# A change to a kernel

A Trainium2 kernel in Tile. Each change is traced through the code before it is run; then its result is given, and at the end why.

## The inputs

From the reference program:

~~~python
D_MODEL = 1024
BATCH = 1
SEQ = 256
DEPTH = 2
GRID_W = 64
CTX_LEN = 256
HEAD_DIM = 64
ATTN_SCALE = HEAD_DIM ** -0.5
CONV_A_CH = D_MODEL // 2
CONV_A_WIDTH = 31
CONV_B_CH = D_MODEL // 2
CONV_B_WIDTH = 3
CONV_SPLITS = [CONV_A_CH, 2 * CONV_A_CH, 2 * CONV_A_CH + CONV_B_CH, 2 * CONV_A_CH + 2 * CONV_B_CH]
CONV_IN_COLS = 2 * CONV_A_CH + 3 * CONV_B_CH
CONV_OUT_ROWS = CONV_A_CH + CONV_B_CH
GQA_Q_HEADS = (D_MODEL // 2) // HEAD_DIM
GQA_KV_HEADS = GQA_Q_HEADS // 4
NA_HEADS = (D_MODEL // 2) // HEAD_DIM
NA_WIN_ROWS = 8
NA_WIN_COLS = 16
Q_BLOCK = 128
ROPE_THETA = 10000.0
ROPE_AXIS_DIM = HEAD_DIM // 2
Q_COLS_C = GQA_Q_HEADS * HEAD_DIM
KV_COLS_C = GQA_KV_HEADS * HEAD_DIM
COLS_D = NA_HEADS * HEAD_DIM
ATTN_SPLITS = [Q_COLS_C, Q_COLS_C + KV_COLS_C, Q_COLS_C + 2 * KV_COLS_C,
               Q_COLS_C + 2 * KV_COLS_C + COLS_D, Q_COLS_C + 2 * KV_COLS_C + 2 * COLS_D]
ATTN_IN_COLS = Q_COLS_C + 2 * KV_COLS_C + 3 * COLS_D
N_GROUPS = 4
DEPTH_2 = 1
def setup_inputs(seed=0):
    out = dict(first_inputs(seed))
    for name, value in second_inputs(seed + 1).items():
        if name != "x":
            out[name + "_2"] = value
    return out
def setup_inputs(seed=0):
    import zlib
    import numpy as np
    out = dict(_drawn_inputs(seed))
    spreads = {}
    factors = {'ctx': 5.836,
     'ada_b': 4.859,
     'conv_a_dw_b': 8.0,
     'conv_a_ln_g': 8.0,
     'conv_a_ln_b': 8.0,
     'q_norm_g': 8.0,
     'k_norm_g': 8.0,
     'na_rel_bias': 8.0,
     'router_b1': 8.0,
     'router_b2': 8.0,
     'b_mod_2': 5.639,
     'norm1_g_2': 6.861,
     'ssm_a_re_2': 64.0,
     'ssm_a_im_2': 64.0,
     'ssm_log_dt_2': 64.0,
     'ssm_b_re_2': 64.0,
     'ssm_b_im_2': 64.0,
     'ssm_c_re_2': 64.0,
     'ssm_c_im_2': 64.0,
     'b_ssm_glu_2': 47.168,
     'kv_norm_g_2': 8.0,
     'idx_k_norm_g_2': 8.0,
     'norm2_g_2': 3.901}
    for name, (base, spread) in spreads.items():
        noise = np.random.default_rng([zlib.crc32(name.encode()), seed]).standard_normal(out[name].shape)
        drawn = base * np.exp(spread * noise) if base else spread * noise
        out[name] = jnp.asarray(drawn.astype(out[name].dtype))
    for name, factor in factors.items():
        out[name] = (out[name] * factor).astype(out[name].dtype)
    return out
~~~

## The kernel

This version passes the check below. Parts that the changes do not touch are left out, as marked.

~~~python
from collections import deque
from contextlib import ExitStack
import numpy as np
import concourse.bass as bass
import concourse.tile as tile
from concourse import mybir
F32 = mybir.dt.float32
F32R = mybir.dt.float32r
I32 = mybir.dt.int32
U32 = mybir.dt.uint32
AF = mybir.ActivationFunctionType
OP = mybir.AluOpType
# ... lines 13 to 15 left out
P = 128
D = 1024
S = 256
NE = 32
# ... lines 20 to 24 left out
EXTRA = (2, 1)
def constants():
    n = np.arange(P)
    parts = {}
# ... lines 29 to 61 left out
class Kernel:
    def __init__(self, ctx, tc, I, out, dbg=None):
# ... lines 64 to 66 left out
        self.cp = ctx.enter_context(tc.tile_pool(name="const", bufs=1))
        self.ring = ctx.enter_context(tc.tile_pool(name="ring", bufs=1))
# ... lines 69 to 72 left out
        self.queue = deque()
        self.deferred = []
        self.bg = []
        self.fillers = deque()
        self.held = None
# ... lines 78 to 80 left out
    def build_stream(self):
        I = self.I
        st = []
        def pk(w, c0, n):
            return w.rearrange("(p k) n -> p k n", p=P)[:, :, c0:c0 + n]
        def kp(w, c0, n):
            return w.rearrange("(k p) n -> p k n", p=P)[:, :, c0:c0 + n]
        def mod(w, sec, halves=(0, 1)):
            for s in sec:
                for h in halves:
                    st.append(("mod", pk(w, s * D + h * 512, 512)))
        ada = [I["ada_w"][0], I["ada_w"][1]]
        wm = I["w_mod_2"][0]
        mod(ada[0], [0, 1])
        cw = I["conv_w_in"][0]
        for s, m in ((1, []), (0, []), (3, [2]), (4, [3]), (2, [4])):
            st.append(("conv", pk(cw, s * 512, 512)))
            mod(ada[0], m)
        st.append(("convo", kp(I["conv_w_out"][0], 0, 512)))
        mod(ada[0], [5], [0])
        st.append(("convo", kp(I["conv_w_out"][0], 512, 512)))
        mod(ada[0], [5], [1])
        mod(ada[1], [0])
        def experts(l):
            for e in range(NE):
                st.append(("gate", I["expert_w_gate"][l][e].rearrange("(p k) n -> p k n", p=P)))
                st.append(("up", I["expert_w_up"][l][e].rearrange("(p k) n -> p k n", p=P)))
                st.append(("down", I["expert_w_down"][l][e].rearrange("(p k) n -> p k n", p=P)))
            for j in range(EXTRA[l]):
                for kind in ("gate", "up", "down"):
                    st.append((kind, (l, j)))
        experts(0)
        mod(ada[1], [1, 2, 3])
        aw = I["attn_w_in"][0]
        for c0, n in ((512, 256), (0, 512), (1280, 512), (1792, 512), (768, 512)):
            st.append(("attn", pk(aw, c0, n)))
        mod(ada[1], [4])
        for h in range(2):
# ... lines 119 to 140 stand in the diff
            st.append(("ffu", pk(I["w_ffn_up_2"][0], j * 512, n)))
            wd = I["w_ffn_down_2"][0]
            st.append(("ffd", wd[j * 512:j * 512 + n, :].rearrange("(k p) n -> p k n", p=P)))
        self.st = st
        self.st_loaded = {}
        self.st_next = 0
        self.st_emit = 0
        self.st_slot = {}
        self.st_free = deque(range(NRING))
        self.st_queue = self.nc.sync
    def st_fill(self):
# ... lines 152 to 159 stand in the diff
                v = self.gather_expert(t, kind, self.ext[l][:, j:j + 1])
            else:
                a, b = ap.shape[1], ap.shape[2]
                v = t[:, 0:a * b].rearrange("p (a b) -> p a b", a=a)
                self.st_queue.dma_start(v, ap)
            self.st_loaded[self.st_emit] = v
            self.st_emit += 1
    def gather_expert(self, t, kind, idx):
        w = self.I["expert_w_" + kind].rearrange("l e (p k) n -> (l e p) (k n)", p=P)
        self.nc.gpsimd.indirect_dma_start(out=t, out_offset=None, in_=w,
                                          in_offset=bass.IndirectOffsetOnAxis(ap=idx, axis=0))
        return t.rearrange("p (k n) -> p k n", k=4 if kind == "down" else 8)
    def w(self, kind):
        i = self.st_next
        assert self.st[i][0] == kind, (self.st[i][0], kind)
        self.st_next += 1
        return self.st_loaded.pop(i), i
    def done(self, *nums):
        self.st_free.extend(self.st_slot.pop(i) for i in nums)
        self.st_fill()
    def push(self, pre, pe):
        self.queue.append((pe, pre() if pre else None))
        while len(self.queue) > LEAD:
            self.pop()
    def pop(self):
        pe, got = self.queue.popleft()
        pe(got)
        self.step()
    def step(self):
# ... lines 189 to 192 left out
        self.tick()
    def after(self, n, f):
        self.deferred.append((n, f))
    def flush(self):
        while self.queue:
            self.pop()
        while self.deferred:
            self.step()
    def tick(self):
        for g in list(self.bg):
            if next(g, self) is self:
                self.bg.remove(g)
    def slowly(self, g, first, n):
        for _ in range(first):
            yield
        for _ in g:
            for _ in range(n):
                yield
    def drain_bg(self):
        while self.bg:
            self.tick()
# ... lines 214 to 220 left out
    def parts(self, hi, lo, x):
        self.act(hi, x, AF.Copy)
        self.tt(lo, x, hi.bitcast(F32), OP.subtract)
    def features(self, w, c0, n, xh, xl, T, post, bank=None):
        nk = w.shape[1]
        def pe(HL):
            H, L = HL
            for b in range((n + P - 1) // P):
                m = min(P, n - b * P)
                cs = slice(b * P, b * P + m)
                a = (bank or self.acc)()
                for k in range(nk):
                    self.mm(a[0:m, 0:T], H[:, k, cs], xh[:, k, 0:T], k == 0, False)
                    self.mm(a[0:m, 0:T], H[:, k, cs], xl[:, k, 0:T], False, False)
                    self.mm(a[0:m, 0:T], L[:, k, cs], xh[:, k, 0:T], False, k == nk - 1)
                post(c0 // P + b, a)
        self.push(lambda: self.split(w[:, :, c0:c0 + n]), pe)
    def tokens(self, w, num, xh, xl, tiles, post, accs=None, first=True, last=True):
        nk, n = w.shape[1], w.shape[2]
        st = accs if accs is not None else {}
        def pe(HL, k):
            H, L = HL
            for t in tiles:
                if t not in st or (accs is None and k == 0):
                    st[t] = self.acc()
                ts = slice(t * P, (t + 1) * P)
                for j in range(2):
                    s, e = first and k + j == 0, last and k + j == nk - 1
                    self.mm(st[t][:, 0:n], xh[:, k + j, ts], H[:, j], s, False)
                    self.mm(st[t][:, 0:n], xl[:, k + j, ts], H[:, j], False, False)
                    self.mm(st[t][:, 0:n], xh[:, k + j, ts], L[:, j], False, e)
                if last and k == nk - 2:
                    post(t, st[t])
            if k == nk - 2 and num is not None:
                self.done(num)
        for k in range(0, nk, 2):
            self.push(lambda k=k: self.split(w[:, k:k + 2]), lambda HL, k=k: pe(HL, k))
# ... lines 258 to 278 left out
    def act(self, out, in_, f, **kw):
        self.nc.scalar.activation(out, in_, f, **kw)
    def tt(self, out, a, b, op):
        self.nc.vector.tensor_tensor(out=out, in0=a, in1=b, op=op)
    def ts(self, out, a, s1, op0, s2=None, op1=None):
        if op1 is None:
            self.nc.vector.tensor_scalar(out=out, in0=a, scalar1=s1, scalar2=None, op0=op0)
        else:
            self.nc.vector.tensor_scalar(out=out, in0=a, scalar1=s1, scalar2=s2, op0=op0, op1=op1)
    def stt(self, out, a, s, b, op0, op1):
        self.nc.vector.scalar_tensor_tensor(out=out, in0=a, scalar=s, in1=b, op0=op0, op1=op1)
# ... lines 290 to 304 left out
    def setup(self):
        nc, I, cp = self.nc, self.I, self.cp
# ... lines 307 to 323 left out
        self.modc = cp.tile([P, 3, 6, 8, 2], F32, name="modc")
        rows = cp.tile([80, P], F32, name="rows")
# ... lines 326 to 336 left out
        self.rows = rows[0:o]
    def setup2(self):
        nc, I, cp = self.nc, self.I, self.cp
        nc.gpsimd.dma_start(self.modb[:, 2], I["b_mod_2"][0].rearrange("(s p k) -> p s k", s=6, p=P))
        self.lncol = cp.tile([P, 4, 2, 8], F32, name="lncol")
        for i, n in enumerate(("ln1_g", "ln1_b", "ln2_g", "ln2_b")):
            nc.gpsimd.dma_start(self.lncol[:, i], I[n].rearrange("l (p k) -> p l k", p=P))
        self.gcol = cp.tile([P, 2, 8], F32, name="gcol")
        nc.gpsimd.dma_start(self.gcol[:, 0], I["norm1_g_2"][0].rearrange("(p k) -> p k", p=P))
        nc.gpsimd.dma_start(self.gcol[:, 1], I["norm2_g_2"][0].rearrange("(p k) -> p k", p=P))
        self.rowt = cp.tile([P, 80], F32, name="rowt")
        self.rb = cp.tile([36, 2], F32, name="rb")
        nc.gpsimd.dma_start(self.rb[0:4], I["router_b1"].rearrange("l n -> n l"))
        nc.gpsimd.dma_start(self.rb[4:36], I["router_b2"].rearrange("l n -> n l"))
        def turn():
            pt = self.pt()
            o = self.rows.shape[0]
            self.tr(pt[:, 0:o], self.rows)
            nc.vector.tensor_copy(self.rowt[:, 0:o], pt[:, 0:o])
        return turn
    def rcol(self, name, i):
        o, n = self.roff[name]
        return self.rowt[:, o + i:o + i + 1]
    def modsec(self, m, s, nsplit=0):
        M = 2 if m == 2 else 4
        cc = self.cc2 if m == 2 else self.cc4
        box = {}
        def job(h, k):
            w, num = box["w"] if k else box.setdefault("w", self.w("mod"))
            sp = k // 2 >= 4 - nsplit
            return (lambda: self.split(w[:, k:k + 2])) if sp else None, lambda HL: pe(HL, w, num, h, k)
        def pe(HL, w, num, h, k):
            if k == 0:
                box["a"] = self.pd() if not self.held or len(self.held) < 2 else self.acc()
            a = box["a"][0:M]
            for j in range(2):
                c = cc[:, k + j]
                if HL:
                    self.mm(a, c, HL[0][:, j], k + j == 0, False)
                    self.mm(a, c, HL[1][:, j], False, k + j == 7)
                else:
# ... lines 378 to 389 stand in the diff
                yield job(h, k)
    def mods(self, m, sec, nsplit=0):
        for s in sec:
            for p in self.modsec(m, s, nsplit):
                self.push(*p)
# ... lines 395 to 403 stand in the diff
            while self.fillers:
                p = next(self.fillers[0], None)
                if p:
                    p[1](None)
                    self.step()
                    break
                self.fillers.popleft()
    def modcol(self, row, M, m, s, hs):
        pt = self.pt()
        for k in range(8):
            v = row[0:M].rearrange("m (p k) -> m k p", k=8)[:, k]
            if hs.start:
                self.mm(pt[hs, k * M:(k + 1) * M], v, self.c("ident")[0:M, 0:M], True, True)
            else:
                self.tr(pt[hs, k * M:(k + 1) * M], v)
        n = M // 2
        v = pt[hs, 0:8 * M].rearrange("p (k i) -> p k i", i=M)
        o = self.modc[hs, m, s, :, 0:n]
        for i in range(n):
            self.tt(o[:, :, i], v[:, :, i], self.modb[hs, m, s], OP.add)
# ... lines 424 to 426 left out
    def put(self, col):
        v = self.small.tile([P, 8], F32, tag="rowcol", bufs=5, name="rowcol")
        self.nc.vector.tensor_copy(v, col)
# ... lines 430 to 432 left out
    def get(self, pool, d, tag, bufs=1):
        t = pool.tile([P, D], F32, tag=tag, bufs=bufs, name=tag)
        self.nc.gpsimd.dma_start(t, d.partition_broadcast(P))
        return t
    def row(self, pool, col, tag, bufs=1):
        return self.get(pool, self.put(col), tag, bufs)
    def bcast_half(self, out, col):
        pd = self.pd()
        for k in range(4):
            self.mm(pd[:, k * P:(k + 1) * P], col[:, k:k + 1].to_broadcast([P, P]), self.c("ident"), True, True)
# ... lines 443 to 449 left out
        st = pool.tile([P, 2, 6], F32, tag="bn", bufs=2, name="bn")
# ... lines 451 to 457 left out
    def fold(self, pool, l, i, m, s_sc, s_sh, n, tag):
        G = pool.tile([P, 2, 2, 8], F32, tag=tag, bufs=1, name=tag)
# ... lines 460 to 465 left out
    def transposed(self, x, T, k, nk=8):
        pt = self.pt()
        for t in range(T):
            self.tr(pt[:, t * P:(t + 1) * P], x[:, t].rearrange("t (p k) -> t k p", k=nk)[:, k])
        return pt
# ... lines 471 to 478 left out
    def prepare(self, pool, x, T, G, xh, xl):
        v = {}
        for k in range(10):
            if k < 8:
                v[k] = pool.tile([P, T * P], F32, tag="v", bufs=3, name="v")
                self.affine(v[k], self.transposed(x, T, k), G, k, T)
            if 1 <= k < 9:
                self.act(xh[:, k - 1], v[k - 1], AF.Copy)
            if k > 1:
                self.tt(xl[:, k - 2], v.pop(k - 2), xh[:, k - 2].bitcast(F32), OP.subtract)
    def conv(self):
        nc, I, tc = self.nc, self.I, self.tc
        with ExitStack() as es:
# ... lines 492 to 495 left out
            xh = pool.tile([P, 8, 512], F32R, name="xh")
            xl = pool.tile([P, 8, 512], F32R, name="xl")
            ya = pool.tile([P, 4, 512], F32, name="ya")
            tmp = pool.tile([P, 4, 2, S], F32, name="tmp")
            es2 = ExitStack()
# ... lines 501 to 511 left out
            G = pool.tile([P, 2, 2, 8], F32, name="G")
# ... lines 513 to 516 left out
            def section(f):
                w, num = self.w("conv")
                def post(c, a):
                    f(c, a.rearrange("p (s t) -> p s t", s=2))
                    if c == 3:
                        self.done(num)
# ... lines 523 to 560 left out
            mods = (p for s in (2, 3, 4) for p in self.modsec(0, s))
# ... lines 562 to 569 left out
            self.drain_bg()
            es2.close()
            mix = es.enter_context(tc.tile_pool(name="mix", bufs=1))
            g1 = [self.row(mix, self.modc[:, 0, 2, :, i], f"g1{i}") for i in range(2)]
            w, num = self.w("convo")
# ... lines 575 to 593 left out
            for c in range(4):
                self.tt(ya[:, c], ya[:, c], rs, OP.mult)
                self.act(ya[:, c], ya[:, c], AF.Silu, scale=self.rcol("conv_a_ln_g", c),
                         bias=self.rcol("conv_a_ln_b", c))
# ... lines 598 to 602 left out
            post = self.mixed(mix, x, 4, 0, g1)
            self.tokens(w[:, 0:4], num, xh, xl, range(4), post(0), accs, False, True)
            w, num = self.w("convo")
# ... lines 606 to 611 left out
    def mixed(self, pool, x, T, l, g1):
        st = pool.tile([P, T, 2, 6], F32, name="bn")
        mv = pool.tile([P, T, 2], F32, name="mv")
        def half(h):
            def post(t, a):
                cs = slice(h * 512, (h + 1) * 512)
                u = pool.tile([P, 512], F32, tag="mo", bufs=2, name="mo")
                self.tt(u, a, g1[t // 2][:, cs], OP.mult)
                if l == 0:
                    self.stt(x[:, t, cs], x[:, t, cs], ALPHA, u, OP.mult, OP.add)
                else:
                    self.tt(x[:, t, cs], x[:, t, cs], u, OP.add)
                self.nc.vector.bn_stats(st[:, t, h], x[:, t, cs])
                if h == 1:
                    self.nc.vector.bn_aggr(mv[:, t], st[:, t])
                    if t == T - 1:
                        self.normed(pool, mv, T, lambda t: x[:, t])
# ... lines 629 to 641 left out
    def mixer_out(self, yh, yl, x, T, l, kind):
        with self.tc.tile_pool(name="mix", bufs=1) as pool:
            g1 = [self.row(pool, self.modc[:, l, 2, :, i], f"g1{i}") for i in range(T // 2)]
            self.folded(l)
            post = self.mixed(pool, x, T, l, g1)
            for h in range(2):
                w, num = self.w(kind)
                self.tokens(w, num, yh, yl, range(T), post(h))
            self.flush()
    def moe(self, l, T):
# ... lines 652 to 654 left out
        if l:
            rows = [self.put(self.lncol[:, 2 + i, l]) for i in range(2)]
        rt = {"wk": self.small.tile([P, 2, T], F32, tag=f"wk{l}", name="wk"),
              "ik": self.small.tile([P, 2, T], I32, tag=f"ik{l}", name="ik")}
        es_rw = ExitStack()
        rp = es_rw.enter_context(tc.tile_pool(name="rw", bufs=1, side="right"))
# ... lines 661 to 663 left out
        with ExitStack() as es:
            mp = es.enter_context(tc.tile_pool(name="moe", bufs=1))
# ... lines 666 to 671 left out
            self.ext[l] = mp.tile([P, 2], I32, name="rows")
            with tc.tile_pool(name="route", bufs=1) as rp:
                self.route(rp, l, T, x, hhl, rt)
            es_rw.close()
            with ExitStack() as es2:
                ep = es2.enter_context(tc.tile_pool(name="exp", bufs=1))
                self.experts(ep, l, T, Y, hhl, rt)
            with ExitStack() as es2:
                ep = es2.enter_context(tc.tile_pool(name="over", bufs=1))
                rv = nc.values_load(rt["nb"][0:1, 0:1], min_val=0, max_val=2 * T,
                                    skip_runtime_bounds_check_because="a count of blocks")
                with tc.If(rv > 0):
                    self.overflow(ep, l, T, rv, hhl, rt)
# ... lines 685 to 708 stand in the diff
                for h in range(2):
                    nc.vector.bn_stats(st[:, t, h], y0[:, h * 512:(h + 1) * 512])
                nc.vector.bn_aggr(mv[:, t], st[:, t])
            self.normed(cp, mv, T, lambda t: ys[t][0])
            if l:
# ... lines 714 to 720 stand in the diff
        i8 = pool.tile([P, 8], U32, tag="pki", name="pki")
        oh = pool.tile([P, NE], F32, tag="pko", name="pko")
        d = pool.tile([P, NE], F32, tag="pkd", name="pkd")
        base = pool.tile([P, 1], F32, tag="pkb", name="pkb")
        tm = pool.tile([P, T, NE], F32, tag="pkt", name="pkt")
# ... lines 726 to 733 left out
        self.stt(rest, oh, -float(SLOTS), rest, OP.mult, OP.add)
# ... lines 735 to 739 left out
        nc.vector.tensor_copy(rows, d[:, 0:1])
        return oh, base
    def route(self, rp, l, T, x, hhl, rt):
# ... lines 743 to 746 left out
        G = self.hG
        hT = rp.tile([P, 8, NT], F32, name="hT")
        for k in range(8):
            self.affine(hT[:, k], self.transposed(x, T, k), G, k, T)
# ... lines 751 to 754 left out
        self.act(LT, a[0:36, 0:NT], AF.Identity, bias=self.rb[:, l:l + 1])
# ... lines 756 to 766 left out
        for _ in range(2):
            self.tt(*los.pop(0), OP.subtract)
        pt = self.pt()
# ... lines 770 to 787 left out
        gi = rp.tile([P, T], F32, name="gi")
# ... lines 789 to 806 left out
        A = rp.tile([P, T, NE], F32, name="A")
# ... lines 808 to 844 left out
        self.g2rows = [self.put(self.modc[:, l, 5, :, i]) for i in range(n)]
    def blocks(self, ep, l, T, rt):
        nc = self.nc
        pr, fi = rt["pr"], rt["fi"]
        self.ts(rt["rest"], rt["cnt"], -float(SLOTS), OP.add)
        keep = ep.tile([P, 2, T], F32, name="keep")
        row = ep.tile([P, 2, T], F32, name="row")
        self.ts(keep, pr, float(SLOTS), OP.is_lt)
        self.stt(row, fi, float(SLOTS), pr, OP.mult, OP.add)
        self.tt(row, row, keep, OP.mult)
        for j in range(EXTRA[l]):
            yield
            e = ep.tile([P, 1], F32, name="e")
            _, base = self.pick(ep, l, T, rt, e, self.ext[l][:, j:j + 1], rt["px"][:, :, j])
            yield
            u = ep.tile([P, 2, T], F32, tag="u", name="u")
            v = ep.tile([P, 2, T], F32, tag="v", name="v")
            self.ts(u, pr, base, OP.subtract)
            self.ts(v, u, 0.0, OP.is_ge)
            self.stt(v, u, float(SLOTS), v, OP.is_lt, OP.mult)
            self.stt(v, fi, e, v, OP.is_equal, OP.mult)
            self.tt(keep, keep, v, OP.add)
            self.stt(u, u, float((NE + j) * SLOTS), v, OP.add, OP.mult)
            self.tt(row, row, u, OP.add)
        nbt = ep.tile([P, NE], F32, name="nbt")
        nbf = ep.tile([P, 2 * T], F32, name="nbf")
        for j in range(2 * T):
            self.ts(nbt, rt["rest"], float(j * SLOTS), OP.is_gt)
            nc.vector.tensor_reduce(out=nbf[:, j:j + 1], in_=nbt, axis=AX.X, op=OP.add)
            if j % 2:
                yield
        nc.vector.tensor_reduce(out=nbt[:, 0:1], in_=nbf, axis=AX.X, op=OP.add)
        nc.vector.tensor_copy(rt["nb"], nbt[:, 0:1])
        self.tt(rt["wk"], rt["wts"], keep, OP.mult)
        nc.vector.tensor_copy(rt["ik"], row)
# ... lines 880 to 899 left out
    def experts(self, ep, l, T, Y, hhl, rt):
# ... lines 901 to 907 left out
        NB = NE + EXTRA[l]
# ... lines 909 to 938 left out
            return [ep.tile([P, 2, 8, P], F32R, tag="xs", bufs=3, name="xs") for _ in range(2)]
        st = {}
# ... lines 941 to 955 left out
        def down(e, wd):
            hs, ls = halves(e)
# ... lines 958 to 969 left out
            w, num = wd
            jobs = []
            for h in range(2):
                cs = slice(h * 512, (h + 1) * 512)
                def end(a, h=h, cs=cs):
                    self.act(lod[hs], a[ls], AF.Copy)
                    self.tt(ysb[hs, cs], a[hs], lod[hs], OP.add)
                    if h == 1:
                        self.done(num)
                        if e % 2:
                            nc.sync.dma_start(Y[(e - 1) * SLOTS:(e + 1) * SLOTS, :], ysb)
                        elif e == NB - 1:
                            nc.sync.dma_start(Y[e * SLOTS:(e + 1) * SLOTS, :], ysb[0:SLOTS])
                jobs += gemm(f"d{h}", lambda: box["hT"], w, 4, cs, self.nsd, end)
# ... lines 984 to 988 left out
        self.push(None, lambda _: [dispatch(cur, OH, k, 4) for k in (4, 5)])
        now = cur
        self.bg += [self.slowly(self.blocks(ep, l, T, rt), 30, 1), self.slowly(self.residual(ep, l, T), 14, 1)]
        if l:
            self.bg.append(self.slowly(self.ssm_tables(), 40, 5))
        full = slice(0, 512)
        behind = None
        for e in range(NB + 1):
            q, j = divmod(e, 4)
            turn, rest = behind or (None, [])
            if e == NB:
                self.push(*turn)
                for p in rest:
                    self.push(*p)
                self.drain_bg()
                break
            hs, ls = halves(e)
            if j == 0:
                now = cur
            xs = now[j // 2][:, j % 2]
            def end_g(a, hs=hs, ls=ls):
                self.act(lo[hs], a[ls], AF.Copy)
                self.tt(g[hs], a[hs], lo[hs], OP.add)
                self.act(sg[hs], g[hs], AF.Silu)
                self.done(ng)
# ... lines 1014 to 1023 stand in the diff
                if e == 0 and i == 0:
                    self.push(None, lambda _, c=cur, o=OH: [dispatch(c, o, k, 4) for k in (6, 7)])
                if i == 1 and turn:
                    self.push(*turn)
            if j == 0 and q + 1 < nq:
                self.push(None, lambda _, q=q: st.update(OH=onehot(q + 1)))
            for p in rest:
                self.push(*p)
            if j >= 2 and q + 1 < nq:
                if j == 2:
                    cur = new_xs()
                n = min(4, NB - 4 * (q + 1))
                for k in range(4 * (j - 2), 4 * (j - 1)):
                    self.push(None, lambda _, k=k, c=cur, n=n: dispatch(c, st["OH"], k, n))
            for p in gemm("u", lambda xs=xs: xs, w, 8, full, self.nsu, end_u):
                self.push(*p)
            behind = down(e, self.w("down"))
        self.flush()
    def overflow(self, ep, l, T, rv, hhl, rt):
        nc, tc, x = self.nc, self.tc, self.x
        hs, ls = slice(0, 64), slice(64, 128)
# ... lines 1045 to 1051 left out
        rows = ep.tile([P, 1], I32, name="rows")
# ... lines 1053 to 1056 left out
        xs = ep.tile([P, 8, P], F32R, name="xs")
# ... lines 1058 to 1061 left out
        def prod(lhs, w, n, cs):
# ... lines 1063 to 1065 left out
            self.act(lo, a[ls], AF.Copy)
            return a
        with tc.For_i(0, rv, 1):
            oh, _ = self.pick(ep, l, T, rt, e, rows, px)
# ... lines 1070 to 1109 left out
    def attn(self):
        nc, I, tc = self.nc, self.I, self.tc
        x = self.x
        with ExitStack() as es:
# ... lines 1114 to 1122 left out
            with tc.tile_pool(name="attni", bufs=1) as ip:
# ... lines 1124 to 1127 left out
            with tc.tile_pool(name="attnr", bufs=1) as hp:
# ... lines 1129 to 1135 left out
            with tc.tile_pool(name="attnh", bufs=1) as hp:
# ... lines 1137 to 1140 left out
    def attn_in(self, pool, x, qT, kT, vc, qdT, kdT, vd):
# ... lines 1142 to 1144 left out
        xh = pool.tile([P, 8, 512], F32R, name="xh")
        xl = pool.tile([P, 8, 512], F32R, name="xl")
        G = self.fold(pool, 0, 2, 1, 1, 0, 2, "G")
# ... lines 1148 to 1196 left out
        w, num = self.w("attn")
        self.tokens(w, num, xh, xl, range(4), post_kv)
        w, num = self.w("attn")
        self.tokens(w, num, xh, xl, range(2), post_q)
        for T, dst in ((512, kdT), (None, None), (S, qdT)):
            w, num = self.w("attn")
# ... lines 1203 to 1205 left out
            def post(c, a, T=T, dst=dst, num=num):
                self.copy(dst[:, c], a[:, 0:T])
                if c == 3:
                    self.done(num)
# ... lines 1210 to 1212 left out
    def heads(self, hp, x, qT, kT, vc, qdT, kdT, vd, oh, ol):
        nc, I = self.nc, self.I
        rb = I["na_rel_bias"]
        bias = hp.tile([P, 8, 2, 4, 64], F32, name="bias")
# ... lines 1217 to 1227 left out
        def head(h, na):
# ... lines 1229 to 1239 left out
            def scores():
# ... lines 1241 to 1243 left out
                for t in range(2):
                    s = self.acc()
                    self.mm(s, q[:, t * P:(t + 1) * P], k, True, not na)
                    if na:
                        self.mm(s[:, 0:S], self.c("flip8"), bias[:, h, t].rearrange("p r c -> p (r c)"), False, True)
                    nc.vector.tensor_reduce(out=m[:, t:t + 1], in_=s, axis=AX.X, op=OP.max)
                    ss.append(s)
                self.ts(m, m, -0.125, OP.mult)
                for t in range(2):
                    p = hp.tile([P, 512], F32, tag="p", bufs=4, name="p")
                    nc.scalar.activation(p, ss[t], AF.Exp, scale=0.125, bias=m[:, t:t + 1],
                                         accum_out=su[:, t:t + 1])
                    ps.append(p)
# ... lines 1257 to 1267 left out
            def values():
# ... lines 1269 to 1271 left out
                self.parts(oh[rs, c], ol[rs, c], pv[rs, 0:S])
# ... lines 1273 to 1275 left out
        for i in range(n + 2):
            if i < n:
                todo[i][0]()
            if 1 <= i < n + 1:
                todo[i - 1][1]()
# ... lines 1281 to 1288 stand in the diff
            self.nc.scalar.activation(hn[:, t], h[:, t], AF.Square, accum_out=ss[:, t:t + 1])
# ... lines 1290 to 1300 stand in the diff
        with ExitStack() as es:
            pool = es.enter_context(tc.tile_pool(name="sec", bufs=1))
            self.dump("x4", h[:, 0:2])
            ath = pool.tile([P, 4, S], F32R, name="ath")
            atl = pool.tile([P, 4, S], F32R, name="atl")
            yh = pool.tile([P, 4, S], F32R, name="yh")
            yl = pool.tile([P, 4, S], F32R, name="yl")
            with ExitStack() as es2:
                q1 = es2.enter_context(tc.tile_pool(name="sec1", bufs=1))
                uh = q1.tile([P, 8, S], F32R, name="uh")
# ... lines 1311 to 1364 stand in the diff
            accs = {}
            for t in range(2):
                for hh in range(2):
                    accs[t, hh] = self.acc()
            ss = pool.tile([P, 2], F32, name="ssf")
            def finish(t, hh, a):
                cs = slice(hh * 512, (hh + 1) * 512)
                u = pool.tile([P, 512], F32, tag="mo", bufs=2, name="mo")
                self.tt(u, a, g2[:, cs], OP.mult)
                self.tt(h[:, t, cs], h[:, t, cs], u, OP.add)
            for j in range(6):
                n = 4 if j < 5 else 2
                (wg, ng), (wu, nu), (wd, nd) = self.w("ffg"), self.w("ffu"), self.w("ffd")
                hv = pool.tile([P, 4, S], F32, tag="hv", bufs=2, name="hv")
                hh_ = pool.tile([P, 4, S], F32R, tag="hh", bufs=2, name="hh")
                hl_ = pool.tile([P, 4, S], F32R, tag="hl", bufs=2, name="hl")
                def post_g(c, a, hv=hv, n=n, ng=ng):
                    self.act(hv[:, c], a[:, 0:S], AF.Silu)
                    if c == n - 1:
                        self.done(ng)
                def post_u(c, a, hv=hv, n=n, nu=nu, hh_=hh_, hl_=hl_):
                    self.tt(hv[:, c], a[:, 0:S], hv[:, c], OP.mult)
                    self.parts(hh_[:, c], hl_[:, c], hv[:, c])
                    if c == n - 1:
                        self.done(nu)
                for c in range(n):
                    self.features(wg, c * P, P, uh, ul, S, post_g, self.pd)
                for c in range(n):
                    self.features(wu, c * P, P, uh, ul, S, post_u, self.pd)
                for hh in range(2):
                    cs = slice(hh * 512, (hh + 1) * 512)
                    last = j == 5
                    def post(t, a, hh=hh, last=last):
                        if last:
                            finish(t, hh, a)
                    self.tokens(wd[:, :, cs], nd if hh else None, hh_, hl_, range(2), post,
                                {t: accs[t, hh] for t in range(2)}, j == 0, last)
            self.flush()
# ... lines 1403 to 1410 left out
    def ssm_tables(self):
# ... lines 1412 to 1428 left out
        oa, _ = self.roff["ssm_a_re_2"]
        ob, _ = self.roff["ssm_a_im_2"]
# ... lines 1431 to 1458 left out
        c0, s0 = pw[:, 0, 0], pw[:, 1, 0]
# ... lines 1460 to 1484 left out
        for i, (x1, x2, op) in enumerate(((bre, bim, OP.subtract), (bim, bre, OP.add))):
            self.tt(t1, x1, cr_b, OP.mult)
            self.tt(t2, x2, ci_b, OP.mult)
            for u in range(2):
                hs = slice(u * 64, (u + 1) * 64)
# ... lines 1490 to 1506 left out
        for k in range(1, 8):
            c0, s0 = pw[:, 0, k - 1], pw[:, 1, k - 1]
# ... lines 1509 to 1539 left out
    def ssm(self, mp, space, xsT, yh, yl):
# ... lines 1541 to 1564 left out
        for it, (half, jj) in enumerate(order):
# ... lines 1566 to 1610 left out
            if jj == 3:
                yield
                for cc in range(2):
                    c = 2 * half + cc
                    self.stt(y[:, cc], xsT[:, c], self.rcol("ssm_d_2", c), y[:, cc], OP.mult, OP.add)
                self.act(y, y, AF.Gelu_apprx_tanh)
                self.parts(yh[:, cs], yl[:, cs], y)
    def middle(self, mp, uh, ul, yh, yl, ath, atl):
# ... lines 1619 to 1628 left out
        xsT = mp.tile([P, 4, S], F32, name="xsT")
        qiT = mp.tile([P, 2, S], F32, name="qiT")
        ckT = mp.tile([P, S], F32, name="ckT")
        kiT = mp.tile([P, S], F32, name="kiT")
        ckv = mp.tile([P, 2, P], F32, name="ckv")
        ki2 = mp.tile([P, 2, 2, 64], F32, name="ki2")
        wi = mp.tile([P, 2, 4], F32, name="wi")
# ... lines 1636 to 1651 stand in the diff
            nc.scalar.activation(sq, a[:, 0:P], AF.Square, accum_out=ss[:, 0:1])
            nc.scalar.activation(sq[:, 0:64], a[:, 384:448], AF.Square, accum_out=ss[:, 1:2])
            r = self.rsqrt(mp, ss[:, 0:1], 1, 1.0 / P, 1e-6, "ra")
            self.stt(ckv[:, t], a[:, 0:P], r, kvg, OP.mult, OP.mult)
            r = self.rsqrt(mp, ss[:, 1:2], 1, 1.0 / 64, 1e-6, "rb")
            for u in range(2):
                self.stt(ki2[:, t, u], a[:, 384:448], r, kig, OP.mult, OP.mult)
# ... lines 1659 to 1665 left out
            self.after(2, turn)
        w2, n2 = self.w("in2")
        for c in range(2):
            self.features(w2, P + c * P, P, uh, ul, S, lambda j, a: self.copy(qiT[:, j - 1], a[:, 0:S]))
        self.tokens(w2, n2, uh, ul, range(2), post_kv)
        w3, n3 = self.w("in2")
        def post_q(c, a):
            self.copy(qT[:, c], a[:, 0:S])
            if c == 3:
                self.done(n3)
# ... lines 1676 to 1687 stand in the diff
        for i in range(2):
            a = self.acc()
            for j in range(2):
                k = 2 * i + j
                self.mm(a[:, j * S:(j + 1) * S], uk[:, k * P:(k + 1) * P], ckT, True, True)
# ... lines 1693 to 1699 left out
        for t, (cs, nk) in enumerate(spans):
            sc = mp.tile([P, S], F32, tag="sc", bufs=2, name="sc")[:, 0:nk]
            for u in range(2):
# ... lines 1703 to 1709 left out
                for g in range(2):
                    h = 2 * g + u
                    self.stt(sc, rl[:, g], wi[:, t, h:h + 1], sc if u + g else cz[:, cs], OP.mult, OP.add)
# ... lines 1713 to 1719 left out
            self.stt(mask[:, cs], mask[:, cs], -BIG, cz[:, cs], OP.mult, OP.add)
# ... lines 1721 to 1762 left out
    def run(self):
        nc, I, tc = self.nc, self.I, self.tc
        self.ext = {}
        self.small = self.ctx.enter_context(tc.tile_pool(name="small", bufs=1))
# ... lines 1767 to 1775 left out
        self.sp = self.es_ssm.enter_context(tc.tile_pool(name="ssm", bufs=1, side="right"))
# ... lines 1777 to 1805 left out
~~~

## The check

Each version is built for the chip and then run in the instruction-level simulator with its race detector on. The run must end, and the outputs must be finite and agree with the reference within bounds. A version can fail by a data race, a semaphore race, a deadlock, NaN or inf, wrong values, a read of memory that it has not written, or a refusal by the build. The simulator fills memory that was never written with NaN and refuses most reads of bytes that still belong to an earlier tile. Tile gives a tile its slot at its first write; tiles of one tag take their slots in the order in which the code first writes them, while other ready work may be reordered; a deadlock over slots is found when the kernel is built. The race detector takes semaphore waits and drains, with what follows from them, as order. Queue order serves between TensorE's matmuls and transposes, except in the row-tile case below; on another engine it does not order a compute instruction's write after an earlier compute instruction's read, whatever the distance. It also counts as data races, when nothing orders them, two engines on one PSUM bank and 32-partition quadrant, reads included; two matmuls from different row tiles of one tiling mode into one bank and quadrant; and two Pool instructions in which different Q7 cores both read or both write the same 16 partitions, the cores being counted from each operand's start partition. A wait on an engine's compute instruction covers its earlier compute instructions. Most reads of SBUF or PSUM bytes last written under another tensor's name are refused, padding included.

## Change 1, to the kernel above

~~~diff
--- before.py
+++ after.py
@@ -119,22 +119,26 @@
             st.append(("attno", kp(I["attn_w_out"][0], h * 512, 512)))
         mod(ada[1], [5])
         experts(1)
-        mod(wm, [0, 1, 2])
+        mod(wm, [0, 1])
         w2 = I["w_in_2"][0]
         st.append(("in2", pk(w2, 0, 512)))
-        st += [("space", None), ("space", None)]
+        st += [("space", F32)] * 3
         for c0, n in ((1024, 452), (512, 512)):
             st.append(("in2", pk(w2, c0, n)))
-        mod(wm, [3, 4, 5])
+        for s, c0 in ((2, 1476), (3, 2500)):
+            for h in range(2):
+                mod(wm, [s], [h])
+                st.append(("in2", pk(w2, c0 + h * 512, 512)))
+        mod(wm, [4])
         wg = I["w_ssm_glu_2"][0]
+        for c0 in (1024, 1536, 0, 512):
+            st.append(("glu", kp(wg, c0, 512)))
+        st.append(("space", F32R))
         for h in range(2):
-            st.append(("in2", pk(w2, 1476 + h * 512, 512)))
-            st.append(("in2", pk(w2, 2500 + h * 512, 512)))
-            st.append(("glu", kp(wg, 1024 + h * 512, 512)))
-            st.append(("glu", kp(wg, h * 512, 512)))
             st.append(("proj", kp(I["w_attn_proj_2"][0], h * 512, 512)))
         for h in range(2):
             st.append(("out2", kp(I["w_out_2"][0], h * 512, 512)))
+        mod(wm, [5])
         for j in range(6):
             n = 512 if j < 5 else 256
             st.append(("ffg", pk(I["w_ffn_gate_2"][0], j * 512, n)))
@@ -152,8 +156,8 @@
         while self.st_emit < len(self.st) and self.st_free and self.st_queue:
             kind, ap = self.st[self.st_emit]
             slot = self.st_slot[self.st_emit] = self.st_free.popleft()
-            t = self.ring.tile([P, 4096], F32, tag=f"w{slot}", name="w")
-            if ap is None:
+            t = self.ring.tile([P, 4096], ap if kind == "space" else F32, tag=f"w{slot}", name="w")
+            if kind == "space":
                 v = t
             elif isinstance(ap, tuple):
                 l, j = ap
@@ -378,12 +382,12 @@
                     self.mm(a, c.bitcast(F32), w[:, k + j], k + j == 0, k + j == 7)
             if k == 6:
                 self.done(num)
-                def end(now):
-                    row = self.small.tile([4, 512], F32, tag="modrow", bufs=1, name="modrow")
+                def end(pool=None):
+                    row = (pool or self.small).tile([4, 512], F32, tag="modrow", bufs=2 if pool else 1, name="modrow")
                     self.act(row[0:M], a, AF.Copy)
                     col = lambda: self.modcol(row, M, m, s, slice(64 * h, 64 * h + 64))
-                    col() if now else self.after(2, col)
-                self.held.append(end) if self.held is not None else end(False)
+                    col() if pool else self.after(2, col)
+                self.held.append(end) if self.held is not None else end()
         for h in range(2):
             box.pop("w", None)
             for k in range(0, 8, 2):
@@ -395,9 +399,9 @@
     def hold(self, n):
         self.held = []
         self.fill(n)
-    def release(self):
+    def release(self, pool):
         for end in self.held:
-            end(True)
+            end(pool)
         self.held = None
     def fill(self, n):
         for _ in range(n):
@@ -685,24 +689,26 @@
         with ExitStack() as es:
             cp = es.enter_context(tc.tile_pool(name="comb", bufs=1))
             ys = [[cp.tile([P, D], F32, tag=f"y{i}", bufs=T, name="y") for i in range(2)] for t in range(T)]
-            if l:
-                rows = [self.get(cp, rows[i], f"row{i}") for i in range(2)]
             for t in range(T):
                 for i in range(2):
                     nc.gpsimd.indirect_dma_start(
                         out=ys[t][i], out_offset=None, in_=Y,
                         in_offset=bass.IndirectOffsetOnAxis(ap=rt["ik"][:, i, t:t + 1], axis=0))
-            g2 = [self.get(cp, self.g2rows[i], f"g2{i}") for i in range(T // 2)]
-            if l == 0:
-                self.fillers.extend(self.modsec(1, s) for s in (1, 2, 3, 4, 5))
-            else:
-                self.fillers.extend(self.modsec(2, s) for s in range(6))
-            self.hold(24)
+                if t == 0:
+                    g2 = [self.get(cp, self.g2rows[i], f"g2{i}") for i in range(T // 2)]
+            if l:
+                rows = [self.get(cp, rows[i], f"row{i}") for i in range(2)]
+            self.fillers.extend(self.modsec(1 + l, s) for s in ((0, 1, 5) if l else range(1, 6)))
             st = cp.tile([P, T, 2, 6], F32, name="bn")
             mv = cp.tile([P, T, 2], F32, name="mv")
             for t in range(T):
                 y0, y1 = ys[t]
                 self.act(y0, y0, AF.Copy, scale=rt["wk"][:, 0, t:t + 1])
+                if t == 0:
+                    self.st_queue = nc.scalar
+                    self.st_fill()
+                    self.st_queue = nc.sync
+                    self.hold(24 - 8 * l)
                 self.stt(y0, y1, rt["wk"][:, 1, t:t + 1], y0, OP.mult, OP.add)
                 self.tt(y0, y0, g2[t // 2], OP.mult)
                 self.tt(y0, y0, x[:, t], OP.add)
@@ -714,7 +720,8 @@
                 for i, op in enumerate((OP.mult, OP.add)):
                     for t in range(T):
                         self.tt(x[:, t], x[:, t], rows[i], op)
-            self.release()
+            else:
+                self.release(cp)
     def pick(self, pool, l, T, rt, e, rows, px):
         nc = self.nc
         m8 = pool.tile([P, 8], F32, tag="pk8", name="pk8")
@@ -1014,10 +1021,12 @@
             w, ng = self.w("gate")
             jobs = gemm("g", lambda xs=xs: xs, w, 8, full, self.nsg, end_g)
             w, nu = self.w("up")
-            def end_u(a, hs=hs, ls=ls, nu=nu):
+            def end_u(a, hs=hs, ls=ls, nu=nu, e=e):
                 self.act(lo[hs], a[ls], AF.Copy)
                 self.tt(g[hs], a[hs], lo[hs], OP.add)
                 self.tt(g[hs], g[hs], sg[hs], OP.mult)
+                if e == NB - 1:
+                    self.st_queue = None
                 self.done(nu)
             for i, p in enumerate(jobs):
                 self.push(*p)
@@ -1281,8 +1290,6 @@
             if 2 <= i:
                 todo[i - 2][2]()
     def rms_mod(self, pool, h, uh, ul, gi, s_sc, s_sh):
-        A = pool.tile([P, 8], F32, tag="rmA", name="rmA")
-        self.tt(A, self.gcol[:, gi], self.modc[:, 2, s_sc, :, 0], OP.mult)
         hn = pool.tile([P, 2, D], F32, tag="hn", name="hn")
         ss = pool.tile([P, 2], F32, tag="ss2", name="ss2")
         for t in range(2):
@@ -1290,11 +1297,12 @@
         r = self.rsqrt(pool, ss, 2, 1.0 / D, 1e-6, "rm")
         for t in range(2):
             self.ts(hn[:, t], h[:, t], r[:, t:t + 1], OP.mult)
-        for k in range(8):
-            v = pool.tile([P, S], F32, tag="rmv", bufs=2, name="rmv")
-            pt = self.transposed(hn, 2, k)
-            self.ts(v, pt[:, 0:S], A[:, k:k + 1], OP.mult, self.modc[:, 2, s_sh, k, 0:1], OP.add)
-            self.parts(uh[:, k], ul[:, k], v)
+        if self.held:
+            self.release(pool)
+        G = pool.tile([P, 2, 1, 8], F32, tag="rmG", name="rmG")
+        self.tt(G[:, 0, 0], self.gcol[:, gi], self.modc[:, 2, s_sc, :, 0], OP.mult)
+        self.nc.vector.tensor_copy(G[:, 1, 0], self.modc[:, 2, s_sh, :, 0])
+        self.prepare(pool, hn, 2, G, uh, ul)
     def second(self):
         nc, I, tc = self.nc, self.I, self.tc
         h = self.x
@@ -1311,54 +1319,54 @@
                 ul = q1.tile([P, 8, S], F32R, name="ul")
                 with tc.tile_pool(name="rm", bufs=1) as rp:
                     self.rms_mod(rp, h, uh, ul, 0, 1, 0)
-                with tc.tile_pool(name="mid", bufs=1) as mp:
-                    self.middle(mp, uh, ul, yh, yl, ath, atl)
+                mp = es2.enter_context(tc.tile_pool(name="mid", bufs=1))
+                ga, gb, nums = self.middle(mp, uh, ul, yh, yl, ath, atl)
                 self.es_ssm.close()
                 gp = es2.enter_context(tc.tile_pool(name="glu", bufs=1))
-                mh = gp.tile([P, 8, S], F32R, name="mh")
-                ml = gp.tile([P, 8, S], F32R, name="ml")
-                ga = gp.tile([P, 4, S], F32, name="ga")
-                gb = gp.tile([P, 4, S], F32, name="gb")
-                gg = gp.tile([P, 4, S], F32, name="gg")
                 g1 = self.row(gp, self.modc[:, 2, 2, :, 0], "g1")
-                for hh in range(2):
-                    def post_a(j, a):
-                        self.act(ga[:, j], a[:, 0:S], AF.Sigmoid)
-                    def post_b(j, a):
-                        self.act(gb[:, j], a[:, 0:S], AF.Sigmoid)
-                    def post_g(j, a, hh=hh):
-                        self.act(gg[:, j], a[:, 0:S], AF.Sigmoid, bias=self.rcol("b_ssm_glu_2", 8 + 4 * hh + j))
-                        self.tt(ga[:, j], ga[:, j], gg[:, j], OP.mult)
-                    def post_v(j, a, hh=hh):
-                        self.stt(ga[:, j], a[:, 0:S], self.rcol("b_ssm_glu_2", 4 * hh + j), ga[:, j], OP.add, OP.mult)
-                    def post_p(j, a, hh=hh):
-                        self.tt(gb[:, j], a[:, 0:S], gb[:, j], OP.mult)
-                        self.tt(ga[:, j], ga[:, j], gb[:, j], OP.add)
-                        self.parts(mh[:, 4 * hh + j], ml[:, 4 * hh + j], ga[:, j])
-                    for kind, n, xs, f in (("in2", P, (uh, ul), post_a), ("in2", P, (uh, ul), post_b),
-                                           ("glu", S, (yh, yl), post_g), ("glu", S, (yh, yl), post_v),
-                                           ("proj", S, (ath, atl), post_p)):
+                def blocks(kind, xh, xl, n, f):
+                    for hh in range(2):
                         w, num = self.w(kind)
-                        def post(j, a, f=f, num=num):
-                            f(j, a)
+                        def post(j, a, hh=hh, num=num):
+                            f(4 * hh + j, a[:, 0:S])
                             if j == 3:
                                 self.done(num)
                         for c0 in range(0, 512, n):
-                            self.features(w, c0, n, xs[0], xs[1], S, post)
+                            self.features(w, c0, n, xh, xl, S, post)
+                def post_g(j, a):
+                    gg = gp.tile([P, S], F32, tag="gg", bufs=2, name="gg")
+                    self.act(gg, a, AF.Sigmoid, bias=self.rcol("b_ssm_glu_2", 8 + j))
+                    self.tt(ga[:, j], ga[:, j], gg, OP.mult)
+                def post_v(j, a):
+                    self.stt(ga[:, j], a, self.rcol("b_ssm_glu_2", j), ga[:, j], OP.add, OP.mult)
+                def post_p(j, a):
+                    self.tt(gb[:, j], a, gb[:, j], OP.mult)
+                    self.tt(ga[:, j], ga[:, j], gb[:, j], OP.add)
+                    self.parts(mh[:, j], ml[:, j], ga[:, j])
+                blocks("glu", yh, yl, S, post_g)
+                blocks("glu", yh, yl, S, post_v)
+                while self.queue:
+                    self.pop()
+                self.drain_bg()
+                space, n5 = self.w("space")
+                mh, ml = (space[:, i * 2048:(i + 1) * 2048].rearrange("p (j t) -> p j t", j=8) for i in range(2))
+                blocks("proj", ath, atl, S, post_p)
                 for hh in range(2):
-                    w, num = self.w("out2")
+                    w, n = self.w("out2")
                     def post(t, a, hh=hh):
                         cs = slice(hh * 512, (hh + 1) * 512)
                         u = gp.tile([P, 512], F32, tag="mo", bufs=2, name="mo")
                         self.tt(u, a, g1[:, cs], OP.mult)
                         self.tt(h[:, t, cs], h[:, t, cs], u, OP.add)
-                    self.tokens(w, num, mh, ml, range(2), post)
+                    self.tokens(w, n, mh, ml, range(2), post)
                 self.flush()
+                self.done(*nums, n5)
         self.dump("h1", h[:, 0:2])
         with ExitStack() as es:
             pool = es.enter_context(tc.tile_pool(name="ffn", bufs=1))
             uh = pool.tile([P, 8, S], F32R, name="uh")
             ul = pool.tile([P, 8, S], F32R, name="ul")
+            self.hold(8)
             self.rms_mod(pool, h, uh, ul, 1, 4, 3)
             g2 = self.row(pool, self.modc[:, 2, 5, :, 0], "g2")
             fg = self.load_bcast(pool, I["final_g_2"], "fg")
@@ -1636,16 +1644,19 @@
         sq = mp.tile([P, P], F32, name="sq")
         ss = mp.tile([P, 2], F32, name="ss")
         w, num = self.w("in2")
-        (space1, num1), (space2, num2) = self.w("space"), self.w("space")
+        (space1, num1), (space2, num2), (space3, num3) = (self.w("space") for _ in range(3))
+        ga, gb = (space3[:, i * 2048:(i + 1) * 2048].rearrange("p (j t) -> p j t", j=8) for i in range(2))
         qT, kT, V = (space2[:, i * 1024:(i + 1) * 1024] for i in range(3))
         qT, kT = (v.rearrange("p (j t) -> p j t", j=4) for v in (qT, kT))
         V = V.rearrange("p (t d) -> p t d", t=2)
         mask = space2[:, 3072:3072 + 3 * P]
+        scan = []
         def post_xs(c, a):
             self.copy(xsT[:, c], a[:, 0:S])
             if c == 3:
                 self.done(num)
-                self.bg.append(self.ssm(mp, space1, xsT, yh, yl))
+                scan.append(self.ssm(mp, space1, xsT, yh, yl))
+                self.bg += scan
         for c in range(4):
             self.features(w, c * P, P, uh, ul, S, post_xs)
         def post_kv(t, a):
@@ -1676,12 +1687,25 @@
                 self.bg.append(self.dsa(mp, cz, uk, uv, qiT, ckT, kiT, wi, qT, kT, V, mask, ath, atl))
         for c in range(4):
             self.features(w3, c * P, P, uh, ul, S, post_q)
+        mods = (p for q in (2, 3) for p in self.modsec(2, q))
+        for dst in (ga, gb):
+            for hh in range(2):
+                for _ in range(4):
+                    self.push(*next(mods))
+                w4, n4 = self.w("in2")
+                def post(j, a, dst=dst, hh=hh, n4=n4):
+                    self.act(dst[:, 4 * hh + j], a[:, 0:S], AF.Sigmoid)
+                    if j == 3:
+                        self.done(n4)
+                for c in range(4):
+                    self.features(w4, c * P, P, uh, ul, S, post)
+        self.mods(2, [4])
         while self.queue:
             self.pop()
-        self.fill(24)
-        self.flush()
-        self.drain_bg()
-        self.done(num1, num2)
+        while scan[0] in self.bg:
+            self.tick()
+        self.done(num1)
+        return ga, gb, (num2, num3)
     def dsa(self, mp, cz, uk, uv, qiT, ckT, kiT, wi, qT, kT, V, mask, ath, atl):
         nc = self.nc
         spans = [(slice(0, P), P), (slice(P, 3 * P), S)]
~~~

### Trace

**1. The hunks.**
- Stream: `mod(wm…)` is split into [0,1], then [2] and [3] interleaved by half with `in2`, then [4], and [5] late. Three F32 `space` entries and one F32R entry replace two. The order becomes four `glu`, space, two `proj`, two `out2`.
- `st_fill`: a space tile takes its dtype from the entry, on tags `w{slot}`.
- `modsec.end` / `release`: the `modrow` tile may come from a given pool, with 2 buffers.
- Combine: the gathers, `g2` and `rows` are reordered; stream loads restart on `nc.scalar`; the hold is 24 jobs or 16; layer 1 no longer releases there.
- `end_u`: `st_queue = None` at the last block.
- `rms_mod`: release inside, a `G` tile [P,2,1,8], `prepare` replaces the loop.
- `second` and `middle`: pool `mid` lives on through glu; ga, gb, mh and ml sit in ring slots; the scan is awaited alone and dsa drains later; `hold(8)` comes before the second `rms_mod`.

**2. Do `w(kind)` calls match the stream?** A section has two halves of four jobs (k = 0, 2, 4, 6). Layer 1's `hold(16)` consumes sections 0 and 1: four `mod` entries. `middle` then takes in2(0), three spaces, in2(1024) and in2(512). Next come four trips of `for _ in range(4): self.push(*next(mods))` followed by `self.w("in2")`. First trip: section 2 half 0, then column 1476. Second: half 1, 1988. Third: section 3 half 0, 2500. Last: half 1, 3012. That is 16 jobs out of 2×8. `self.mods(2, [4])` takes two more. Then 4 glu, space, 2 proj, 2 out2, and `hold(8)` takes section 5's two halves, the remaining filler, before ffg. The kinds agree throughout.

**3. Are entries loaded when asked for?** `st_loaded.pop(i)` fails if `st_emit` has not passed i. `NRING` and `LEAD` are left out. In `middle`, three spaces are held. The first `mod` is asked for after ten pushes beyond the first in2's own four, and that in2 frees its slot at `c == 3`. Later each item is followed by four pushes of its own and four of its neighbour. After `while self.queue: self.pop()` and `self.done(num1)`, only two slots are held while glu runs. Before `proj` the queue is drained, so space and both proj entries need just five slots in all. Nothing printed shows a shortage.

**4. Does `st_queue = None` starve anything?** At e = NB-1, `end_u` stops loads before `self.done(nu)`. The last `down` must already be emitted. The last gate's `self.done(ng)` frees and fills before that, and down(NB-2) was pushed ahead of the u jobs (`for p in rest`), so at that point only up and down of NB-1 are needed. The loads restart at t == 0 with `self.st_queue = nc.scalar; self.st_fill()`, immediately before `hold`, and go on with `nc.sync` at each `done`. Whether `overflow` takes stream weights is in left-out lines; no `self.w` stands in its printed ones. Loads issued from the scalar queue are HWDGE as on sync, and Tile supplies their waits.

**5. PSUM held across moe(1) and `second`.** `box["a"] = self.pd() if not self.held or len(self.held) < 2 else self.acc()` gives two pd and two acc tiles for 16 jobs, against two and four before. Until `release(pool)` in `rms_mod`, the printed lines write no other pd or acc; `transposed` and `modcol` use pt. The FFN hold keeps two pd tiles, and `features(…, self.pd)` comes only after the release. No cycle forms: each held tile's reader, `self.act(row[0:M], a, AF.Copy)`, waits on nothing behind it.

**6. Are modulation columns written before they are read?** `G[:, 0, 0]` reads section 1 and `G[:, 1, 0]` section 0, after `self.release(pool)`, which calls `col()` at once. `g1` reads section 2, whose deferred `col` needs two steps and gets them from the in2 pops that follow. The FFN reads section 4, whose last `col` runs at latest in the `self.flush()` after out2. Section 5 is released inside the second `rms_mod`, before `g2 = self.row(…)`. In layer 0, `release(cp)` stands under `else:` at the end, with `cp` still open. `modrow` with two buffers: the third row waits for the first row's `modcol`, which is written earlier in code.

**7. `prepare` with T = 2.** v has 3 buffers. At k = 0 v0 is written; k = 1 writes v1 and xh0; k = 2 writes v2 and xh1, and pops v0 into xl0; k = 3 takes v0's slot after its two readers. At k = 8, xh7 and xl6; at k = 9, xl7. All eight columns are 256 wide. `affine` is left out; G has the axes of `fold`'s [P,2,2,8] with one image, which fits T // 2 = 1. Its index order cannot be seen, and neither can `fold`'s writes.

**8. The ring views.** ga and gb are F32 halves of space3, 8×256 = 2048 each, ending at 4096. Each block is written by the Sigmoid in `middle` before `post_g` (ga) or `post_p` (gb) multiplies it. mh and ml are halves of the F32R space, written by `self.parts` per j = 0..7 before out2's `tokens` reads them, so the matmul operands carry F32R from their writers. `hi.bitcast(F32)` is taken of a contiguous row. `post_p` names mh before its assignment textually, but runs only after it. The slots are freed by `self.done(*nums, n5)` after `flush`, so no later load is coded ahead of the last read.

**9. Scan and dsa lifetimes.** Does glu read yh unfinished? `while scan[0] in self.bg: self.tick()` runs the generator to its end, including the last `self.parts(yh…)`, and then `es_ssm.close()`. `scan` is non-empty because the queue, hence `post_xs` c = 3, has been popped. dsa's arguments are mp tiles, space2 views and ath/atl; mp stays open in es2 and space2 is still held. `self.drain_bg()` precedes proj, which reads ath. dsa ticks among glu features as it did among `post_q` features; each of those takes an acc and releases it alone.

**10. Values.** glu columns come as 1024, 1536, 0, 512; the biases are `8 + j` and `j` for j = 0..7, equal to the old `8 + 4*hh + j` and `4*hh + j`. ga = sig·sig, then (value+bias)·ga, plus proj·gb: the same formula.

**11. Space.** glu shrinks from about 36 KiB to 10 while `mid` persists, after the right-side ssm pool has closed; that pool coexisted with `mid` before. The `rm` and `ffn` pools gain about 5 KiB: two modrow at 2 KiB and one more v. The ffn total cannot be formed, but ffn opens after sec, sec1, mid and ssm have closed.

**12. Weighing.** No printed line yields a fault. The riskiest new access is mh/ml in a recycled ring slot, closed by the F32R entry, the writes of all j and `done` after `flush`. Residual doubt sits in the left-out `affine`, `NRING` and pool sizes. The forecast is a pass.

Verdict before the run: it passes the check (chance of passing: 82 in 100).

### Result

The version passed the check.

## Why change 1 passed

A near version read memory that it had not written, or went out of bounds:

~~~text
RuntimeError: Attempt to read data for sbuf tensor modc_103 (id: 18) accessed memory that's uninitialized
~~~

From that version to this one:

~~~diff
--- before.py
+++ after.py
@@ -699,5 +699,5 @@
             if l:
                 rows = [self.get(cp, rows[i], f"row{i}") for i in range(2)]
-            self.fillers.extend(self.modsec(1 + l, s) for s in range(1 - l, 6))
+            self.fillers.extend(self.modsec(1 + l, s) for s in ((0, 1, 5) if l else range(1, 6)))
             st = cp.tile([P, T, 2, 6], F32, name="bn")
             mv = cp.tile([P, T, 2], F32, name="mv")
~~~

The fragile place is which generator the FFN hold takes. `self.w("mod")` asserts only the kind, while the section number s in `modsec` decides which columns of `modc` `modcol` writes. So matching kinds do not prove matching sections.

In layer 1, `self.hold(24 - 8 * l)` runs 16 jobs, eight per section: sections 0 and 1. `middle` takes 2, 3 and 4 through its own generators, `(p for q in (2, 3) for p in self.modsec(2, q))` and `self.mods(2, [4])`. The list `(0, 1, 5)` therefore leaves only section 5 for `self.hold(8)`, and the stream places `mod(wm, [5])` just there. `rms_mod` then releases the hold, running `modcol` for section 5 before `g2 = self.row(pool, self.modc[:, 2, 5, :, 0], "g2")`.

The near version queued `range(1 - l, 6)`, that is 0 to 5. After 16 jobs the head of the fillers is section 2, so `hold(8)` multiplies section 5's weights but writes them into section 2's columns. No printed call then writes section 5, and the `g2` row is likely the read refused as uninitialized `modc_103`; the message names no reader. The rule comes from the code plus the check's refusal of unwritten reads.

On a chip. No chip run of this version is shown, and a pass in the simulator leaves that open.

The trace in hindsight. The forecast was right. Step 2 decided it: it counted 16 jobs for sections 0 and 1, four explicit `mod` trips, two more from `mods(2, [4])`, and gave `hold(8)` "section 5's two halves, the remaining filler". Step 6 put that release before `g2`.

One side remark in step 9 is false: `dsa` did not tick among the `post_q` features before the change. Its `self.bg.append` directly follows `self.done(n3)` under `if c == 3:` in `post_q`, so it starts only when the last of those features ends. The old code then ticked it in `fill(24)` and the drains, and the new code ticks it first among the Sigmoid `in2` features and the `mod` jobs. The verdict did not rest on this. Steps 3, 4 and 7 rested partly on left-out lines (`NRING`, `LEAD`, `overflow`, `affine`). The result settles those doubts for this check: stream loads arrived in time, `G`'s layout agreed with the reference, and the pools fitted.

To carry over. When a change reorders a weight stream and splits its consumers between a filler list and explicit generators, match each entry's section number, not only its asserted kind, with the generator that takes it, and find the write of every section before its first read.
